# A change to a kernel

A Trainium2 kernel in raw Bass. Each change is traced through the code before it is run; then its result is given, and at the end why.

## The inputs

From the reference program:

~~~python
D_MODEL = 1024
BATCH = 1
SEQ = 256
DEPTH = 2
DEC_BATCH = 8
DEC_SEQ = 8
PAST_LEN = 2048
PAGE_SIZE = 128
N_PAIRS = DEPTH // 2
D_A = D_MODEL // 2
CONV_A = 31
D_INNER = D_MODEL
SSM_HEADDIM = 64
SSM_HEADS = D_INNER // SSM_HEADDIM
SSM_GROUPS = 2
SSM_STATE = 128
SSM_CONV = 4
CONV_DIM = D_INNER + 2 * SSM_GROUPS * SSM_STATE
SSD_CHUNK = 128
HEAD_DIM = 64
N_HEADS = (D_MODEL // 2) // HEAD_DIM
N_KV = 2
ROT_DIM = HEAD_DIM // 4
ROPE_THETA = 500000.0
IDX_HEADS = 4
IDX_DIM = 64
TOPK_MAX = 256
Q_BLOCK = 128
D_D = D_MODEL // 2
CONV_D = 3
D_FF = 2816
N_EXPERTS = 8
TOP_K = 2
EPS = 1e-6
NEG = -1e30
E_SPLIT = [D_A, D_A, D_INNER, CONV_DIM, SSM_HEADS]
O_SPLIT = [N_HEADS * HEAD_DIM, N_KV * HEAD_DIM, N_KV * HEAD_DIM, IDX_HEADS * IDX_DIM, IDX_DIM, IDX_HEADS, D_D, D_D, D_D]
E_IN = sum(E_SPLIT)
O_IN = sum(O_SPLIT)
E_MIX = D_A + D_INNER
O_MIX = N_HEADS * HEAD_DIM + D_D
kernel_name = 'hybrid_conformer_ssd_dsa_decoder_step'
F32 = jnp.float32
~~~

The reference program's inputs, by name, type and shape:

~~~text
x_prompt: float32 [1, 256, 1024]
x_sample: float32 [8, 8, 1024]
state_conv_a: float32 [1, 8, 30, 512]
state_ssm: float32 [1, 8, 16, 64, 128]
state_conv_b: float32 [1, 8, 3, 1536]
cache_k: float32 [1, 160, 128, 2, 64]
cache_v: float32 [1, 160, 128, 2, 64]
cache_kidx: float32 [1, 160, 128, 64]
state_conv_d: float32 [1, 8, 2, 512]
page_table: int32 [8, 16]
e_norm_mix: float32 [1, 1024]
e_w_in: float32 [1, 1024, 3600]
e_conv_a_w: float32 [1, 31, 512]
e_conv_a_b: float32 [1, 512]
e_ln_a_g: float32 [1, 512]
e_ln_a_b: float32 [1, 512]
e_conv_b_w: float32 [1, 4, 1536]
e_conv_b_b: float32 [1, 1536]
e_dt_bias: float32 [1, 16]
e_a_log: float32 [1, 16]
e_d_skip: float32 [1, 16]
e_ssm_norm: float32 [1, 1024]
e_w_out: float32 [1, 1536, 1024]
e_norm_ffn: float32 [1, 1024]
e_w_gate: float32 [1, 1024, 2816]
e_w_up: float32 [1, 1024, 2816]
e_w_down: float32 [1, 2816, 1024]
o_norm_mix: float32 [1, 1024]
o_w_in: float32 [1, 1024, 2628]
o_q_norm: float32 [1, 64]
o_k_norm: float32 [1, 64]
o_kidx_g: float32 [1, 64]
o_kidx_b: float32 [1, 64]
o_conv_d_w: float32 [1, 3, 512]
o_w_out: float32 [1, 1024, 1024]
o_norm_ffn: float32 [1, 1024]
o_w_router: float32 [1, 1024, 8]
o_b_router: float32 [1, 8]
o_we_gate: float32 [1, 8, 1024, 2816]
o_we_up: float32 [1, 8, 1024, 2816]
o_we_down: float32 [1, 8, 2816, 1024]
~~~

## The kernel

This version passes the check below. Parts that the changes do not touch are left out, as marked.

~~~python
from contextlib import ExitStack
import concourse.bass as bass
from concourse import mybir
from concourse.alu_op_type import AluOpType as ALU
F32 = mybir.dt.float32
F32R = mybir.dt.float32r
I32 = mybir.dt.int32
U32 = mybir.dt.uint32
ACT = mybir.ActivationFunctionType
AX = mybir.AxisListType.X
ds = bass.ds
P = 128
WORDS = 53184
KEPT = 34437
D = 1024
KD = D // P
SEQ = 256
NB = 8
NT = 8
NS = NB * NT
T = SEQ + NS
TILES = [(0, 0, P), (1, P, P), (2, 2 * P, NS)]
DA = 512
CA = DA // P
# ... lines 25 to 34 left out
NE = 8
PAST = 2048
PAGE = 128
N_POOL = 160
NPG = PAST // PAGE
# ... lines 40 to 49 left out
HD = 64
# ... lines 51 to 103 left out
NRING = 7
# ... lines 105 to 128 left out
class Own:
    def __init__(self, eng, semaphore):
        self.eng, self.semaphore, self.n = eng, semaphore, 0
    def mark(self, ins):
        ins.then_inc(self.semaphore, 1)
        self.n += 1
    def wait(self, behind=0):
        if self.n > behind:
            self.eng.wait_ge(self.semaphore, self.n - behind)
    def link(self, ins):
        self.mark(ins)
        self.wait()
def step_program(nc, inp, out):
    with ExitStack() as ctx:
# ... lines 143 to 154 left out
        psum = ctx.enter_context(nc.psum_tensor("psum", [P, 8 * 512], F32))
        sems = {}
        def sem(name):
            if name not in sems:
                sems[name] = ctx.enter_context(nc.semaphore(name))
            return sems[name]
        where = [FIXED]
        def at(off, *dims):
            n = 1
            for d in dims:
                n *= d
            if off >= KEPT:
                v = zone[:, off - KEPT:off - KEPT + n]
            else:
                assert off + n <= KEPT
                v = arena[:, off:off + n]
            if len(dims) == 2:
                v = v.rearrange("p (a b) -> p a b", a=dims[0])
            elif len(dims) == 3:
                v = v.rearrange("p (a b c) -> p a b c", a=dims[0], b=dims[1])
            elif len(dims) == 4:
                v = v.rearrange("p (a b c d) -> p a b c d", a=dims[0], b=dims[1], c=dims[2])
            return v
# ... lines 178 to 200 left out
        def bank(i, *dims):
            v = psum[:, 512 * i:512 * i + 512]
            if dims:
                n = 1
                for d in dims:
                    n *= d
                v = psum[:, 512 * i:512 * i + n]
                if len(dims) == 2:
                    v = v.rearrange("p (a b) -> p a b", a=dims[0])
                elif len(dims) == 3:
                    v = v.rearrange("p (a b c) -> p a b c", a=dims[0], b=dims[1])
            return v
        const = new(NCONST)
        K = {n: const[:, o:o + w] for n, (o, w) in CONST.items()}
        ident = K["ident"]
# ... lines 216 to 233 left out
        pages = new(P)
        ss = new(3)
        ms = new(3)
        rstd = new(3)
        FREE = where[0]
# ... lines 239 to 331 left out
        v_new = new(NB, P)
# ... lines 333 to 336 left out
        HALF_B = where[0]
# ... lines 338 to 340 left out
        REP = where[0]
# ... lines 342 to 347 left out
        mx, nmx, sums, rsum = new(8), new(8), new(8), new(8)
# ... lines 349 to 367 left out
        assert MIX1 + KD * T + KEYS <= HALF_B
        relu_p = at(ZB + 3 * 1092, 4, SEQ)
        sc_p = at(ZB + 3 * 1092 + 4 * SEQ, 2, SEQ)
        KIDX = NPG * HD
        KIDX_AT = [RING + NSLOT0 * STEP + KIDX * b if b < 6 else HEAD_ROW + KIDX * (b - 6) for b in range(NB)]
        kidx = [at(o, NPG, HD) for o in KIDX_AT]
        kidxT = [at(o, NPG // 2, P) for o in KIDX_AT]
# ... lines 375 to 380 left out
        V_SLOT = [9, 11, 1, 2, 4, 5, 13, 14]
        OUT_SLOT = [(10, 6), (12, 7)]
        PAIRS = [2, 3, 1, 0]
        TURNS_K = [2, 3, 1, 0]
# ... lines 385 to 387 left out
        k_pages = [at(kv_slot(n), NPG, P) for n in K_SLOT]
        k_T = [at(kv_slot(n), PAST) for n in K_SLOT]
        v_pages = [at(kv_slot(n), NPG, P) for n in V_SLOT]
# ... lines 391 to 396 stand in the diff
        probs_p = at(B3, 8, SEQ)
        probs_pT = at(HT, 8, 2, P)
        PIECES0 = [3, 3, 3, 2, 0, 0]
        def ring(n):
            return RING + PIECE * ((n + 1) % NRING)
        HI_AT = [RING + PIECE * (NRING + i) for i in range(3)]
        where[0] = FREE
        x_hi, x_lo = at_parts(where[0], 3, D), at_parts(where[0] + 3 * D, 3, D)
        where[0] += 6 * D
        H_AT = [RING + PIECE * (NRING + 3), where[0]]
# ... lines 407 to 413 stand in the diff
        HI_AT.append(where[0])
        where[0] += PIECE
        gain3 = at(ZB + KEYS + 2 * PAST, D)
# ... lines 417 to 419 left out
        logits, routed, gate, rank = new(3, NE), new(3, NE), new(3, NE), new(3, NE)
        top, first, second = new(3, 8), new(3, NE), new(3, NE)
        top_i = new(3, 8).bitcast(U32)
        top_f = new(3, 8)
        counts, more, before = new(NE), [new(NE) for _ in range(NBLOCK - 1)], new(NE)
        upto = [new(16), new(16)]
        over_e, over_at, over_rank = new(NOVER + 1), new(NOVER), new(3, 1)
        over_i = new(NOVER + 1).bitcast(I32)
        gap, e_gap, g_one, g_two = new(3), new(3), new(3), new(3)
        assert where[0] <= ZB + KEYS + 2 * PAST
        MAIN, TURN = pieces_of(NE), pieces_of(1)
        assert len(MAIN) == NE * A_TURN and len(TURN) == A_TURN and A_TURN % NRING == 0
# ... lines 432 to 439 left out
        GATE, UP, DOWN, TURNS = 0, 2, 4, 6
        LANDED = [("weights0", 48 * 4), ("weights1", 48 * 3), ("weights2", 48 * 4)] + \
# ... lines 442 to 450 left out
        def ring_sem(i):
            return sem(LANDED[(i + 1) % NRING][0])
        def ring_landed(i):
            return LANDED[(i + 1) % NRING][1] + 16 * (i // NRING + 1)
# ... lines 455 to 458 left out
        PIECE1_COLS = {p: cols for p, _, cols in pieces1}
        def piece1(p):
            return at(RING + PIECE1_AT[p], KD, PIECE1_COLS[p])
# ... lines 462 to 468 stand in the diff
        CUM, CB, AROW, STATES, RESULTS, CARRIED = 3, 4, (0, 1), (5, 6), (2, 7), (3, 4)
        MIX = {(0, 0): (5, 0), (0, 1): (6, 0), (0, 2): (2, 0), (1, 2): (2, NS), (1, 0): (7, 0), (1, 1): (3, 0)}
        CARRY = [(0, 2, 0), (0, 2, 1), (0, 2, 2), (1, 0, 0), (1, 0, 1), (1, 0, 2), (1, 1, 0), (1, 1, 1)]
        def values_sem(b):
            return sem(VALUES[b // 2][0])
        def values_in(q):
            return sem(VALUES[q][0]), VALUES[q][1] + 2 * 16 * NPG
        KEY_PARTS = [(0, 0, 512), (0, 512, 512), (1, 0, 512), (1, 512, 512), (1, PAST // 2, NT)]
# ... lines 477 to 515 left out
        def _(sp):
# ... lines 517 to 521 left out
            sp.dma_start(const, inp["constants"]).then_inc(sem("const_in"), 16)
            def load_piece0(n):
                name, k0, nk, c0, nc_ = pieces0[n]
# ... lines 525 to 564 left out
            ids = [sp.alloc_register(f"page_{u}") for u in range(4)]
            def load_pages(b, buffer, name):
                with sp.Fori(0, NPG // 4) as j4:
                    sp.load(ids, pages.bitcast(I32)[0:1, ds(j4 * 4 + b * NPG, 4)])
                    for u in range(4):
                        page = sp.snap(ids[u], min_val=0, max_val=N_POOL - 1)
                        src = inp[name][0, ds(page, 1)]
                        src = src.rearrange("a p d -> p a d" if name == "cache_kidx" else "a p g d -> p a (g d)")
                        sp.dma_start(buffer[b][:, ds(j4 * 4 + u, 1), :], src).then_inc(sem(f"pages_in{b // 2}"), 16)
            sp.wait_ge(sem("const_in"), 32)
            for j in range(NSTEP):
                if j < NSLOT0:
                    if j == 1:
                        sp.wait_ge(sem("h_stored0"), 64)
# ... lines 579 to 584 left out
            for (p, c0, nc_), (signal, last) in zip(pieces1, (("ff_used", 10), ("ff_used", 10), ("ff_used", 11), ("ff_used", 11),
                                                              ("ff_used", 11), ("tok_mm", 6))):
                sp.wait_ge(sem(signal), last)
                sp.dma_start(piece1(p), inp["o_w_in"][0, :, c0:c0 + nc_].rearrange("(k p) n -> p k n", p=P)
                             ).then_inc(sem(f"piece{p}"), 16)
            for q in PAIRS:
# ... lines 591 to 599 left out
            for part in (1, 0):
                for h in range(2):
                    w = inp["o_w_out"][0, :, 512 * h:512 * h + 512]
                    dst = out_piece(h, part)
                    if part:
                        sp.dma_start(dst, w[512:, :].rearrange("(k p) n -> p k n", p=P)).then_inc(sem("out0"), 16)
                        continue
                    sp.wait_ge(sem("s_kept"), 2 * h + 2)
# ... lines 608 to 613 stand in the diff
                name = {"G": "o_we_gate", "U": "o_we_up", "D": "o_we_down"}[kind]
                w = inp[name][0, e:e + 1] if isinstance(e, int) else inp[name][0, ds(e, 1)]
                if kind == "D":
                    r0 = 1024 * c + 256 * q
                    w = w[:, r0:r0 + 256, :]
# ... lines 619 to 623 left out
            for i, (kind, e, c, q, _, _) in enumerate(MAIN):
                if i == 0:
                    sp.wait_ge(sem("pv_mm"), 6)
                elif i == 2:
                    sp.wait_ge(sem("nmx_ready"), 4)
                elif i >= NRING:
                    sp.wait_ge(sem("piece_used"), i - NRING + 1)
                if i == NRING - 1:
                    sp.wait_ge(*reached("x3_lo_p_ready"))
                load_piece(i, kind, c, q, e)
            def overflow(w):
                e = sp.value_load(over_i[0:1, ds(w, 1)], min_val=0, max_val=NE - 1)
                base = (w + NE) * A_TURN
                for i, (kind, _, c, q, _, _) in enumerate(TURN):
# ... lines 638 to 649 stand in the diff
                pool.dma_start(dst, src).then_inc(sem(signal), 16)
            pr = param_rows
            load(pr[0:31, 0:512], inp["e_conv_a_w"][0], "params_in")
            load(pr[31:32, 0:512], inp["e_conv_a_b"], "params_in")
            load(pr[32:33, 0:512], inp["e_ln_a_g"], "params_in")
            load(pr[33:34, 0:512], inp["e_ln_a_b"], "params_in")
            load(pr[34:37, 0:512], inp["o_conv_d_w"][0], "params_in")
            load(pr[0:4, 512:2048], inp["e_conv_b_w"][0], "params_in")
            load(pr[4:5, 512:2048], inp["e_conv_b_b"], "params_in")
            for i, n in enumerate(("e_norm_mix", "e_norm_ffn", "e_ssm_norm", "o_norm_mix", "o_norm_ffn")):
                load(pr[i:i + 1, 2048:3072], inp[n], "params_in")
            sa = inp["state_conv_a"][0].rearrange("(h b) t c -> h (b t) c", h=2)
            for h in range(2):
                load(state_a[0:120, h, :], sa[h], "states_in")
            load(state_b[0:24, :], inp["state_conv_b"][0].rearrange("b t c -> (b t) c"), "states_in")
            def rsqrt(dst, src, n, count):
                pool.wait_ge(sem("ms_ready"), count)
                pool.tensor_tensor(dst, src, K["half"][:, 0:1].to_broadcast([P, n]) if n > 3 else K["half"][:, 0:n],
                                   ALU.pow).then_inc(sem("rstd_ready"), 1)
            pool.wait_ge(sem("const_in"), 32)
            rsqrt(rstd, ms, 3, 1)
            for n in rows:
                load(rows[n], inp[n][0].partition_broadcast(P), "rows_in")
            load(w_dt, inp["e_w_in"][0, :, E_IN - NH:E_IN].rearrange("(k p) n -> p k n", p=P), "rows_in")
            load(w_router, inp["o_w_router"][0].rearrange("(k p) n -> p k n", p=P), "rows_in")
            load(out["s_conv_a"][0, :, 0:WA - 1 - NT, :], inp["state_conv_a"][0, :, NT:WA - 1, :], "tails_stored")
# ... lines 676 to 702 left out
            ids = [pool.alloc_register(f"value_page_{u}") for u in range(4)]
            def load_values(b):
                with pool.Fori(0, NPG // 4) as j4:
                    pool.load(ids, pages.bitcast(I32)[0:1, ds(j4 * 4 + b * NPG, 4)])
                    for u in range(4):
                        page = pool.snap(ids[u], min_val=0, max_val=N_POOL - 1)
                        pool.dma_start(v_pages[b][:, ds(j4 * 4 + u, 1), :],
                                       inp["cache_v"][0, ds(page, 1)].rearrange("a p g d -> p a (g d)")
                                       ).then_inc(values_sem(b), 16)
            for count, columns in ((1, ((1024, 1088, "kidx"),)), (3, ((512, 640, "k"), (640, 768, "v")))):
                pool.wait_ge(sem("rot_ready"), count)
                for i, t0, n in TILES:
                    for a, b, name in columns:
# ... lines 716 to 720 left out
                        load(dst, tok[0:n, i, a:b], "kv_stored")
                if count == 1:
                    rsqrt(qk_rs, qk_ms, 30, 8)
            pool.wait_ge(sem("cg_mm"), CA)
            load_values(4)
            load_values(5)
            pool.wait_ge(sem("rotT_mm"), 8)
            pool.wait_ge(sem("kv_stored"), 16 * 9)
            load_values(6)
            load_values(7)
            pool.wait_ge(*reached("conv_d_ready"))
            pool.wait_ge(sem("tails1_mm"), 2)
            for b in range(NB):
                load(v_new[0:NT, b, :], v_tok[b * NT:b * NT + NT, 2, :], "v_new_in")
            pool.wait_ge(sem("tails1_ready"), 2)
            load(out["p_conv_d"][0, 0], tail_dp[0:2, :], "tails1_stored")
            load(out["s_conv_d"][0].rearrange("b t c -> (b t) c"), tail_ds[0:16, :], "tails1_stored")
            pool.wait_ge(sem("scores_mm"), 3)
# ... lines 739 to 751 stand in the diff
            pool.wait_ge(sem("kv_stored"), 16 * 9)
            pool.wait_ge(sem("tails1_stored"), 32)
        @block.scalar
        def _(act):
            own = Own(act, sem("act_step"))
            def norm(k, xn=xn):
                for i, t0, n in TILES:
                    act.activation(xn[0:n, i, :], x[0:n, i, :], ACT.Square,
                                   accum_out=ss[0:n, i:i + 1]).then_inc(sem("ss_ready"), 1)
# ... lines 761 to 824 left out
            act.activation(neg_a, neg_a, ACT.Copy, scale=-1.0).then_inc(*reaches("neg_a_ready"))
            act.wait_ge(*reached("dt_abs_ready"))
            own.link(act.activation(dt_log, dt_abs, ACT.Exp, scale=-1.0))
            act.activation(dt_log, dt_log, ACT.Ln, bias=1.0).then_inc(*reaches("dt_log_ready"))
# ... lines 829 to 837 left out
            act.wait_ge(sem("tails_stored"), 16 * 12)
# ... lines 839 to 850 left out
            act.activation(decs, bank(CUM)[:, 448:512].rearrange("p (c b) -> p c b", c=KD), ACT.Exp).then_inc(*reaches("decs_ready"))
# ... lines 852 to 865 left out
            def group_squares(i):
                n = TILES[i][2]
                act.wait_ge(sem("y_ready"), i + 1)
                for g in range(2):
                    act.activation(unused[0:n, 8 * g:8 * g + 8, :], y[i][0:n, 8 * g:8 * g + 8, :], ACT.Square,
                                   accum_out=gs[0:n, g:g + 1]).then_inc(sem("gs_ready"), 1)
# ... lines 872 to 877 left out
            for c in range(CA):
                act.activation(mixT[:, c, :], ua[:, c, :], ACT.Silu, scale=vecA[:, c, 32:33],
                               bias=vecA[:, c, 33:34]).then_inc(sem("ya_ready"), 1)
# ... lines 881 to 890 left out
            act.wait_ge(sem("p_ssm_stored"), 16)
            act.wait_ge(sem("x_ready"), 6)
# ... lines 893 to 927 left out
            act.wait_ge(sem("x_ready"), 12)
# ... lines 929 to 944 left out
            act.activation(w_idx, tok[:, :, 1088:1092], ACT.Copy,
                           scale=4 ** -0.5 * HD ** -0.5).then_inc(sem("v_ready"), 1)
# ... lines 947 to 1000 left out
            def keep_scores(q):
                act.wait_ge(sem("scores_mm"), PAIRS.index(q) + 1)
# ... lines 1003 to 1005 left out
            def exp_prompt(i):
                act.wait_ge(sem("nmx_p_ready"), i + 1)
                for h in range(8):
                    ins = act.activation(probs_p[:, h, :], probs_p[:, h, :], ACT.Exp, bias=nmx[:, h:h + 1],
                                         scale=HD ** -0.5, accum_out=sums[:, h:h + 1])
# ... lines 1011 to 1042 left out
            exp_prompt(1)
            keep_scores(3)
            turn_prompt(1)
            keep_scores(1)
# ... lines 1047 to 1054 stand in the diff
                many, last = probsT[q % 2]
                for g in range(5):
                    act.wait_ge(sem("pt_mm"), 5 * q + g + 1)
                    if g < 4:
                        copy(many[:, 4 * g:4 * g + 4, :], bank(TURNED[g % 2], 4, P), "pt_ready")
                    else:
                        copy(last[0:NT, :], bank(TURNED[0])[0:NT, 0:P], "pt_ready")
            for q in range(NB // 2):
                exp_pair(q)
                turn_pair(q)
# ... lines 1065 to 1072 stand in the diff
                act.activation(x_hi[:, i, :], xn3[i], ACT.Copy).then_inc(sem("x3_hi"), 1)
            act.wait_ge(sem("x_ready"), 20)
            squares3(2)
            def piece_hi(i, base, laps, kind, c):
# ... lines 1077 to 1083 left out
            def gathered(n, pair, k, width_):
                act.wait_ge(*behind("gather_mm", n + 1))
                src = bank(TURNS + (k + 1) % 2, 2, width_)
                act.activation(moe_h[pair % 2][:, :, k, 0:width_], src, ACT.Copy).then_inc(sem("h_ready"), 1)
# ... lines 1088 to 1090 left out
            def after_piece(i, used, n, main, e, kind, c, q, last, follows):
                if kind == "G" and last:
# ... lines 1093 to 1096 left out
                if kind == "D" and c == 2 and last:
                    act.wait_ge(sem("piece_used"), used + i + 1)
                    act.activation(moe_y[:, 0], banks(DOWN, D), ACT.Copy).then_inc(sem("y_hi"), 1)
                if last and follows and follows[0] == "T":
                    e_, c_ = follows[1:]
# ... lines 1102 to 1107 stand in the diff
                piece_hi(i, None, 0, MAIN[i][0], MAIN[i][2])
            act.wait_ge(*reached("gap_ready"))
            act.activation(e_gap, gap, ACT.Exp).then_inc(*reaches("e_gap_ready"))
            for k in range(KD):
                gathered(k, 0, k, 256)
            def gather_next(e, k):
                if e % 2 and e < NE - 1:
                    gathered(8 * (e // 2 + 1) + k, e // 2 + 1, k, 256)
            for i, (kind, e, c, q, last, follows) in enumerate(MAIN):
                gathers = kind == "D" and c == 1
                if gathers:
# ... lines 1119 to 1121 left out
                    if last:
# ... lines 1123 to 1125 left out
                if gathers and not last:
                    gather_next(e, 2 * q + 1)
                after_piece(i, 0, e, True, e, kind, c, q, last, follows)
            def overflow(w):
                n = w + NE
                for k in range(KD):
                    gathered(w * KD + (NE // 2 * KD + k), 0, k, P)
# ... lines 1133 to 1141 left out
        def _(pe):
            def mm(dst, w, m, start, stop):
                return pe.matmul(dst, w, m, start=start, stop=stop)
            def norm(k, xn=xn):
                for i, t0, n in TILES:
                    pe.wait_ge(sem("xn_ready"), 3 * k + i + 1)
                    for g in range(2):
# ... lines 1149 to 1151 left out
                        ins.then_inc(sem("xnT_mm"), 1)
# ... lines 1153 to 1253 left out
            for i, t0, n in TILES:
                tri = K["tri_p"] if i < 2 else K["tri_s"][0:64, :]
                last = ones if i < 2 else K["last_s"][0:64, :]
# ... lines 1257 to 1281 left out
            def exponents(i):
                n = TILES[i][2]
                mask = mask_r if i < 2 else mask_s_r[0:NS, :]
# ... lines 1285 to 1399 left out
            def mix_out(i, halves):
                t0, n = TILES[i][1:]
                for at_, k in enumerate([4, 5, 6, 7, 0, 1, 2, 3, 8, 9, 10, 11]):
                    for h in halves:
                        b_, r0 = MIX[h, i]
# ... lines 1405 to 1431 left out
            for m in range(CHUNKS + 1):
                if m < CHUNKS:
                    pe.wait_ge(sem("split_lo"), split_at("gu", m))
                    for i, b_, signal in ((0, 6, "ff_gate_mm"), (1, 7, "ff_up_mm")):
                        if m:
                            pe.wait_ge(sem("ff_silu" if b_ == 6 else "ff_ready"), m)
# ... lines 1438 to 1458 left out
            def turn_kidx(rows_):
                for b in rows_:
                    if b % 2 == 0:
                        pe.wait_ge(sem(f"pages_in{b // 2}"), 2 * 16 * NPG)
# ... lines 1463 to 1529 left out
            for g in range(2):
                for odd in range(2):
                    if g:
                        pe.wait_ge(sem("relu_s_ready"), odd + 1)
                    for b in range(4 * g, 4 * g + 4):
                        r0, h0 = 32 * (b % 4), 64 * odd
# ... lines 1536 to 1552 left out
            def turn_group(q, n):
                b, g = 2 * q + n // 4, n % 4
                at_ = 8 * TURNS_K.index(q) + n
                if n == 0:
                    pe.wait_ge(sem(f"pages_in{q}"), 4 * 16 * NPG)
                if at_ >= 2:
                    pe.wait_ge(sem("kT_ready"), at_ - 1)
# ... lines 1560 to 1565 left out
            def scores(q):
                n = PAIRS.index(q)
                pe.wait_ge(sem("kT_ready"), 8 * TURNS_K.index(q) + 8)
                pair = [(b, 64 * (b % 2)) for b in (2 * q, 2 * q + 1)]
# ... lines 1570 to 1619 left out
            for i, t0, n in TILES:
                ins = pe.transpose(bank(7)[:, t0:t0 + n], tok[0:n, i, 512:640], ident[0:n, 0:n])
# ... lines 1622 to 1630 left out
            for c in range(CA):
                ins = pe.transpose(bank(6)[0:2, c * P:(c + 1) * P], cd_p[:, c, SEQ:SEQ + 2], ident)
            ins.then_inc(sem("tails1_mm"), 1)
            for c in range(CA):
                ins = pe.transpose(bank(7)[0:16, c * P:(c + 1) * P], cd_last[:, c, :], ident)
# ... lines 1636 to 1642 left out
            scores_prompt(1)
            turn_prompt(0)
            pe.wait_ge(sem("s_p_taken"), 2)
            scores(3)
# ... lines 1647 to 1656 stand in the diff
            def out_sample(part):
                t0 = TILES[2][1]
                for k in range(CA):
                    for h in range(2):
                        ins = mm(bank(4)[NS * h:NS * h + NS, :], mix1T[:, CA * part + k, t0:t0 + NS], out_piece(h, part)[:, k, :],
                                 k == 0, k == CA - 1)
                        if k == CA - 1:
                            ins.then_inc(sem("out1_mm"), 1)
            def mask(q):
                if q:
                    pe.wait_ge(sem("nmx_ready"), q)
                for c, (u, lo, w) in enumerate(KEY_PARTS[:4]):
                    half = slice(NS * u, NS * u + NS)
# ... lines 1670 to 1676 stand in the diff
                    for c in range(4 if g < 4 else 1):
                        w = P if g < 4 else NT
                        k0 = (4 * g + c) * P
                        ins = pe.transpose(bank(TURNED[g % 2])[0:w, c * P:(c + 1) * P], probs[q % 2][:, k0:k0 + w], ident)
                    ins.then_inc(sem("pt_mm"), 1)
            def weigh_pair(q):
# ... lines 1683 to 1698 stand in the diff
                for g in range(2):
                    for c in range(4):
                        ins = pe.transpose(bank(2 * i + g, 4, n)[:, c, :], xn3[i][0:n, (4 * g + c) * P:(4 * g + c + 1) * P], ident[0:n, 0:n])
                    ins.then_inc(sem("xnT_mm"), 1)
            def logits_of(i):
                n = TILES[i][2]
                pe.wait_ge(sem("hT_ready"), 18 + 2 * i + 2)
                for k in range(KD):
                    ins = mm(bank(6)[0:n, NE * i:NE * i + NE], hT3(i, k // 4)[:, k % 4, :], w_router[:, k, :], k == 0, k == KD - 1)
# ... lines 1708 to 1713 left out
            for q in range(NB // 2):
                mm(bank(7)[:, NT * q:NT * q + NT], rep_mask[half, q, :], bias_s[half, lo:lo + w], True, True)
            mask(0)
            pe.wait_ge(sem("out0"), 32)
            pe.wait_ge(sem("pt_prompt_ready"), 8)
            out_sample(1)
            mask(1)
# ... lines 1721 to 1751 stand in the diff
            pe.wait_ge(*reached("routed_ready"))
            for i, t0, n in TILES:
                for j in range(i + 1):
                    nj = TILES[j][2]
                    ins = mm(bank(7)[0:n, NE * i:NE * i + NE], (ones if j < i else K["tri_p"])[0:nj, 0:n],
                             routed[0:nj, j, :], j == 0, j == i)
            for j in range(3):
                nj = TILES[j][2]
                ins = mm(bank(7)[:, 3 * NE:4 * NE], ones[0:nj, :], routed[0:nj, j, :], j == 0, j == 2)
            ins.then_inc(*reaches("rank_mm"))
            def gather(p, k, width_):
                b_ = bank(TURNS + (k + 1) % 2, 2, width_)
                for part, src in enumerate((x_hi, x_lo)):
                    for i in range(3):
                        ins = mm(b_[:, part, :], src[:, i, k * P:(k + 1) * P], sel[p % 2][:, i, 0:width_], i == 0, i == 2)
                ins.then_inc(behind("gather_mm"), 1)
            def turn_sel(e):
                for i, t0, rows_ in TILES:
                    ins = pe.transpose(bank(TURNS)[:, t0:t0 + rows_],
                                       sel[e // 2 % 2][0:rows_, i, P * (e % 2):P * (e % 2) + P].bitcast(F32), ident[0:rows_, 0:rows_])
                ins.then_inc(sem("selT_mm"), 1)
            def back(e, g, b_):
                i, h = g // 2, g % 2
                t0, rows_ = TILES[i][1:]
                for part in range(2):
                    ins = mm(bank(b_)[0:rows_, :], selT[e % 2][:, t0:t0 + rows_], moe_y[:, part, 512 * h:512 * h + 512],
                             part == 0, part == 1)
                ins.then_inc(behind("back_mm"), 1)
            def experts(pieces, order, used, main, n_of):
                i = 0
                for kind, e, c in order:
                    n = n_of(e)
                    earlier = not main or n + c > 0
                    if kind == "T":
                        pe.wait_ge(*behind("ff_made", n * 3 + c + 1))
                        if main and c == 1 and e:
                            pe.wait_ge(sem("back_added"), 6 * n)
# ... lines 1789 to 1806 left out
                    while i < len(pieces) and pieces[i][0:3] == (kind, e, c):
# ... lines 1808 to 1811 left out
                        for u in range(2):
# ... lines 1813 to 1818 left out
                            else:
                                at_ = P * (e % 2)
# ... lines 1821 to 1828 left out
                            if main and u == 1 and e and g is not None:
                                if g >= 2:
                                    pe.wait_ge(sem("back_added"), 6 * (n - 1) + g - 1)
# ... lines 1832 to 1858 left out
            def overflow(w):
                n = w + NE
                pe.wait_ge(sem("back_added"), n * 6)
                pe.wait_ge(sem("sel_ready"), w + (NE // 2 + 1))
                for k in range(KD):
                    if k >= 2:
                        pe.wait_ge(sem("h_ready"), w * KD + (NE // 2 * KD + k - 1))
                    gather(0, k, P)
                pe.wait_ge(sem("h_ready"), w * KD + (NE // 2 * KD + KD))
# ... lines 1868 to 1873 left out
        def _(dve):
            own = Own(dve, sem("dve_step"))
            def norm(k, gain, xn=xn):
                dve.wait_ge(sem("ss_ready"), 3 * (k + 1))
                dve.tensor_scalar(ms, ss, 1.0 / D, EPS, ALU.mult, ALU.add).then_inc(sem("ms_ready"), 1)
                dve.wait_ge(sem("rstd_ready"), RSTD[k])
# ... lines 1880 to 1884 left out
                for i, t0, n in TILES:
                    for g in range(2):
                        dve.wait_ge(sem("xnT_mm"), 6 * k + 2 * i + g + 1)
# ... lines 1888 to 1902 left out
            def conv(dst_p, dst_s, src_p, src_s, taps, bias, width, signal):
                for j in range(width):
                    for dst, src in ((dst_p, src_p[:, j:j + SEQ]), (dst_s, src_s[:, :, j:j + NT])):
                        if j:
                            own.wait(1)
# ... lines 1908 to 1917 left out
            for c in range(CA):
                own.wait()
# ... lines 1920 to 1925 left out
            def steps():
# ... lines 1927 to 1933 left out
            def variance():
# ... lines 1935 to 1937 left out
                own.wait()
# ... lines 1939 to 1947 left out
            def running_sums():
                own.mark(dve.memset(at_parts(CUM_AT, 3 * P)[0:48, :].bitcast(F32), 0.0))
                own.wait()
# ... lines 1951 to 1955 left out
                own.wait()
# ... lines 1957 to 1962 left out
            within = {3: steps, 4: centre, 9: variance, 10: running_sums, 11: diagonal}
# ... lines 1964 to 1992 left out
            def gated(i):
                n = TILES[i][2]
                dve.wait_ge(sem("y_mm"), i + 1)
                if i:
# ... lines 1997 to 2001 left out
                    for g in range(2):
                        r0 = NS * g if i == 2 else 0
# ... lines 2004 to 2006 left out
                    own.wait()
# ... lines 2008 to 2027 left out
            def normed(i):
                n = TILES[i][2]
                dve.wait_ge(sem("rstd_ready"), 2 + i)
# ... lines 2031 to 2097 left out
            def add_mixed(count, h, i):
                n = TILES[i][2]
                b_, r0 = MIX[h, i]
                dve.wait_ge(sem("mix_out_mm"), count)
                v = x[0:n, i, 512 * h:512 * h + 512]
                dve.tensor_tensor(v, v, bank(b_)[r0:r0 + n, :], ALU.add).then_inc(sem("x_ready"), 1)
# ... lines 2104 to 2119 left out
            def split_lo(kind, m):
                dve.wait_ge(sem("split_hi"), split_at(kind, m))
                parts_ = to_split(kind, m)
# ... lines 2123 to 2125 left out
                if kind == "down" and m % 2:
                    dve.wait_ge(sem("split_lo"), split_at(kind, m))
                    dve.sem_inc(sem("ff_used"), 1)
# ... lines 2129 to 2156 left out
            own.wait()
# ... lines 2158 to 2164 left out
            dve.tensor_tensor(ki, ki, ki_s.unsqueeze(2).to_broadcast([P, 3, HD]), ALU.subtract).then_inc(*reaches("ki_centred"))
            dve.wait_ge(*reached("ki_squared"))
            own.link(dve.reduce_sum(ki_v, rope_t[0].rearrange("p a b c -> p a (b c)")[:, :, 0:64], AX))
            dve.tensor_scalar(ki_ms, ki_v, 1.0 / HD, EPS, ALU.mult, ALU.add).then_inc(sem("ms_ready"), 1)
            def rotate(a, heads, count):
# ... lines 2170 to 2177 left out
                own.wait()
                own.mark(dve.tensor_tensor(one, t[0], t[1], ALU.subtract))
                own.mark(dve.tensor_tensor(two, t[2], t[3], ALU.add))
                own.wait()
                dve.sem_inc(sem("rot_ready"), 1)
            dve.wait_ge(sem("rstd_ready"), 7)
# ... lines 2184 to 2192 left out
            own.wait()
            dve.sem_inc(sem("rot_ready"), 1)
# ... lines 2195 to 2209 left out
            for i in range(2):
# ... lines 2211 to 2213 left out
                for h in range(1, 4):
                    own.mark(dve.scalar_tensor_tensor(v, relu_p[:, h, :], w_idx[:, i, h:h + 1], v, ALU.mult, ALU.add))
                    own.wait()
# ... lines 2217 to 2237 left out
            def qk_sums():
                dve.wait_ge(*reached("qk_squared"))
                own.link(dve.reduce_sum(qk_ss, squares1.rearrange("p a (h d) -> p (a h) d", d=HD), AX))
                dve.tensor_scalar(qk_ms, qk_ss, 1.0 / HD, EPS, ALU.mult, ALU.add).then_inc(sem("ms_ready"), 1)
            def qk_rotate():
                dve.wait_ge(sem("rstd_ready"), 8)
# ... lines 2244 to 2246 left out
                own.wait()
# ... lines 2248 to 2251 left out
                own.wait()
# ... lines 2253 to 2286 left out
            def prompt_max(i):
# ... lines 2288 to 2294 left out
                dve.reduce_max(mx, probs_p, AX).then_inc(sem("s_p_taken"), 1)
                dve.wait_ge(sem("s_p_taken"), i + 1)
                dve.tensor_scalar(nmx, mx, -HD ** -0.5, None, ALU.mult).then_inc(sem("nmx_p_ready"), 1)
            def prompt_probs(i):
                dve.wait_ge(sem("exp_p_ready"), i + 1)
                dve.reciprocal(rsum, sums).then_inc(sem("rsum_p_ready"), 1)
            def choose_halves(between):
                rounds = TOPS // 8
                for n in range(rounds):
                    at_ = 2 * n if n < rounds // 2 else 2 * (rounds - 1 - n) + 1
# ... lines 2305 to 2310 left out
            def join_halves():
# ... lines 2312 to 2317 left out
                own.wait()
# ... lines 2319 to 2323 left out
                own.wait()
# ... lines 2325 to 2330 left out
                own.wait()
# ... lines 2332 to 2338 left out
            def add_out(n, i, h, b_):
                rows_ = TILES[i][2]
                r0 = NS * h if i == 2 else 0
                dve.wait_ge(sem("out1_mm"), n)
                v = x[0:rows_, i, 512 * h:512 * h + 512]
                dve.tensor_tensor(v, v, bank(b_)[r0:r0 + rows_, :], ALU.add).then_inc(sem("x_ready"), 1)
            def mask_scores(q):
                p = probs[q % 2]
                dve.wait_ge(sem("masked_mm"), q + 1)
                dve.wait_ge(sem("s_kept"), 8)
                if q >= 2:
                    dve.wait_ge(sem("pt_mm"), 5 * (q - 1))
                if q == 0:
                    v = s_new.rearrange("p a b -> p (a b)")
                    own.link(dve.tensor_tensor(v, v, bank(7)[:, 0:4 * NT], ALU.add))
# ... lines 2354 to 2390 stand in the diff
            def normed3(i):
                n = TILES[i][2]
                dve.scalar_tensor_tensor(xn3[i][0:n, :], x[0:n, i, :], rstd[0:n, i:i + 1], gain3[0:n, :],
                                         ALU.mult, ALU.mult).then_inc(sem("xn_ready"), 1)
            def turned_x(i):
                n = TILES[i][2]
# ... lines 2397 to 2422 stand in the diff
            dve.wait_ge(sem("x3_hi"), 3)
            dve.tensor_tensor(x_lo[:, 2, :], xn3[2], x_hi[:, 2, :].bitcast(F32), ALU.subtract).then_inc(*reaches("x3_lo_ready"))
            dve.wait_ge(*reached("logits_mm"))
            b_r = rows["o_b_router"]
            own.mark(dve.tensor_tensor(logits[:, 0:2], bank(6)[:, 0:16].rearrange("p (a b) -> p a b", a=2),
                                       b_r.unsqueeze(1).to_broadcast([P, 2, NE]), ALU.add))
            own.mark(dve.tensor_tensor(logits[0:NS, 2], bank(6)[0:NS, 16:24], b_r[0:NS], ALU.add))
            own.wait()
            for i in range(3):
                own.mark(dve.max(top[:, i, :], logits[:, i, :]))
            own.wait()
            for i in range(3):
                own.mark(dve.max_index(top_i[:, i, :], top[:, i, :], logits[:, i, :]))
            own.wait()
            own.link(dve.tensor_copy(top_f, top_i))
            for i in range(3):
                for k, a in ((0, first), (1, second)):
                    own.mark(dve.tensor_scalar(a[:, i, :], K["slots"][:, 0:NE], top_f[:, i, k:k + 1], None, ALU.is_equal))
            own.wait()
# ... lines 2442 to 2447 left out
            own.wait()
            own.link(dve.tensor_copy(counts, bank(7)[:, 3 * NE:4 * NE]))
# ... lines 2450 to 2472 left out
            own.wait()
# ... lines 2474 to 2479 left out
            own.wait()
# ... lines 2481 to 2487 left out
            for w in range(NOVER):
                own.mark(dve.tensor_scalar(before, total, float(w), 0.0, ALU.is_le, ALU.add, accum_out=over_e[:, w:w + 1]))
                own.wait()
                own.mark(dve.tensor_tensor(before, before, more[0], ALU.mult))
                own.wait()
# ... lines 2493 to 2497 left out
            def added(n, g, b_, weight):
# ... lines 2499 to 2502 left out
                dve.scalar_tensor_tensor(v, bank(b_)[0:rows_, :], weight(i)[0:rows_], v, ALU.mult, ALU.add
                                         ).then_inc(sem("back_added"), 1)
# ... lines 2505 to 2536 left out
            def overflow(w):
# ... lines 2538 to 2542 left out
                fill(0, 0, lambda i: over_rank[:, i, :], lambda i: routed[:, i, ds(e_, 1)]).then_inc(sem("sel_ready"), 1)
# ... lines 2544 to 2562 left out
def kernel(**inputs):
# ... lines 2564 to 2570 left out
    inp = {n: nc.dram_tensor(n, a.shape, mybir.dt.from_np(a.dtype), kind="ExternalInput").ap()
# ... lines 2572 to 2576 left out
~~~

## The check

Each version is built for the chip and then run in the instruction-level simulator with its race detector on. The run must end, and the outputs must be finite and agree with the reference within bounds. A version can fail by a data race, a semaphore race, a deadlock, NaN or inf, wrong values, a read of memory that it has not written, or a refusal by the build. The simulator fills memory that was never written with NaN and refuses most reads of bytes that still belong to an earlier tile.

## Change 1, to the kernel above

~~~diff
--- before.py
+++ after.py
@@ -391,6 +391,7 @@
         s_kept = [at(kv_slot(n), PAST) for n in S_SLOT]
         probs = [at(B3, KEYS), at(FREE, KEYS)]
         LAST16 = ZB + KEYS + 2 * PAST + 2 * DA
+        weighed = at(REP + 4 * P, P)
         assert LAST16 + P <= WORDS
         probsT = [(at(HT, NPG, P), at(HT + PAST, P)), (at(kv_slot(8), NPG, P), at(LAST16, P))]
         bg = at(MIX1, CA, T)
@@ -407,7 +408,7 @@
         where[0] += 2 * KD * 256
         moe_h = [at_parts(o, 2, KD, 256) for o in H_AT]
         xn3 = [at(RING, D), at(RING + D, D), at(where[0] + 2 * D, D)]
-        HT3 = [FREE + 2064, HALF_B]
+        HT3 = [FREE + 2 * D, HALF_B]
         moe_silu, moe_ff = new(1024), new(1024)
         turned = at_parts(where[0], 2, 1024)
         where[0] += 2 * 1024
@@ -462,7 +463,7 @@
         def out_piece(h, part):
             return at(kv_slot(OUT_SLOT[h][part]), CA, 512)
         RSTD = [1, 5, 6, 9]
-        VALUES = [("h_stored0", 64), ("h_stored1", 64), ("p_ssm_stored", 16), ("tails_stored", 192)]
+        VALUES = [("h_old0", 32), ("h_stored1", 64), ("p_ssm_stored", 16), ("tails_stored", 192)]
         def hT3(i, g):
             return at(HT3[g], 4, 2 * P)[:, :, P * i:P * i + P] if i < 2 else at(HT + 4 * NS * g, 4, NS)
         KV, QI, DIN, TURN2, TURNED = (3, 4, 0), (5, 6, 1), 3, (4, 5), (5, 6)
@@ -608,6 +609,15 @@
                     for g in range(2):
                         sp.dma_start(dst[64 * g:64 * g + 64, :, :],
                                      w[256 * g:256 * g + 256, :].rearrange("(r d) n -> d r n", d=HD)).then_inc(sem("out1"), 16)
+            for b in range(2):
+                sp.wait_ge(sem("nmx_ready"), b + 1)
+                with sp.Fori(0, NPG // 4) as j4:
+                    sp.load(ids, pages.bitcast(I32)[0:1, ds(j4 * 4 + b * NPG, 4)])
+                    for u in range(4):
+                        page = sp.snap(ids[u], min_val=0, max_val=N_POOL - 1)
+                        sp.dma_start(v_pages[b][:, ds(j4 * 4 + u, 1), :],
+                                     inp["cache_v"][0, ds(page, 1)].rearrange("a p g d -> p a (g d)")
+                                     ).then_inc(values_sem(b), 16)
             sp.wait_ge(sem("tails1_stored"), 32)
             sp.dma_start(gain3, inp["o_norm_ffn"][0].partition_broadcast(P)).then_inc(sem(LANDED[NRING][0]), 16)
             def load_piece(i, kind, c, q, e):
@@ -638,12 +648,6 @@
                     sp.wait_ge(sem("piece_used"), base + max(0, i - NRING + 1))
                     load_piece(i, kind, c, q, e)
             while_overflow(sp, overflow)
-            sp.wait_ge(sem("overflow_added"), 1)
-            for i, t0, n in TILES:
-                sp.wait_ge(sem("back_added"), 6 * NE - 4 + 2 * i)
-                sp.dma_start(out["y_prompt"][0, t0:t0 + n, :] if i < 2 else out["y_sample"].rearrange("b t d -> (b t) d"),
-                             x[0:n, i, :]).then_inc(sem("y_stored"), 16)
-            sp.wait_ge(sem("y_stored"), 48)
         @block.gpsimd
         def _(pool):
             def load(dst, src, signal):
@@ -739,13 +743,13 @@
             load_values(2)
             pool.wait_ge(sem("scores_mm"), 4)
             load_values(3)
-            for b in range(2):
-                pool.wait_ge(sem("nmx_ready"), b + 1)
-                load_values(b)
-            rsqrt(rstd[:, 0:2], ms[:, 0:2], 2, 9)
-            rsqrt(rstd[:, 2:3], ms[:, 2:3], 1, 10)
+            for i in range(3):
+                rsqrt(rstd[:, i:i + 1], ms[:, i:i + 1], 1, 9 + i)
+            pool.wait_ge(sem("back_added"), 6 * NE)
             while_overflow(pool, lambda w: pool.wait_ge(sem("back_added"), w * 6 + 6 * NE + 6))
-            pool.sem_inc(sem("overflow_added"), 1)
+            load(out["y_prompt"][0].rearrange("(a p) d -> p a d", p=P), x[:, 0:2, :], "y_stored")
+            load(out["y_sample"].rearrange("b t d -> (b t) d"), x[0:64, 2, :], "y_stored")
+            pool.wait_ge(sem("y_stored"), 32)
             pool.wait_ge(sem("h_stored0"), 64)
             pool.wait_ge(sem("h_stored1"), 64)
             pool.wait_ge(sem("tails_stored"), 16 * 12)
@@ -1047,8 +1051,8 @@
             keep_scores(0)
             def exp_pair(q):
                 act.wait_ge(sem("nmx_ready"), q + 1)
-                act.activation(probs[q % 2], probs[q % 2], ACT.Exp, bias=nmx[:, 0:1], scale=HD ** -0.5,
-                               accum_out=sums[:, 0:1]).then_inc(sem("exp_ready"), 1)
+                act.activation(probs[q % 2], probs[q % 2], ACT.Exp, bias=nmx[:, q:q + 1], scale=HD ** -0.5,
+                               accum_out=sums[:, q:q + 1]).then_inc(sem("exp_ready"), 1)
             def turn_pair(q):
                 if q >= 2:
                     act.wait_ge(sem("pv_mm"), 2 * q - 2)
@@ -1065,8 +1069,8 @@
             def squares3(i):
                 n = TILES[i][2]
                 act.activation(xn3[i][0:n, :], x[0:n, i, :], ACT.Square, accum_out=ss[0:n, i:i + 1]).then_inc(sem("ss_ready"), 1)
-            act.wait_ge(sem("x_ready"), 18)
             for i in range(2):
+                act.wait_ge(sem("x_ready"), 16 + 2 * i)
                 squares3(i)
             for i in range(2):
                 act.wait_ge(sem("xn_ready"), 9 + i + 1)
@@ -1102,6 +1106,7 @@
                     act.wait_ge(*behind("turned", (n + (e_ - e)) * 3 + c_ + 1))
                     act.activation(turned[:, 0, 0:COLS[c_]], banks(TURNS, COLS[c_]), ACT.Copy).then_inc(sem("turned_hi"), 1)
             act.wait_ge(sem("xn_ready"), 12)
+            act.wait_ge(sem("xnT_mm"), 23)
             act.activation(x_hi[:, 2, :], xn3[2], ACT.Copy).then_inc(sem("x3_hi"), 1)
             act.wait_ge(sem("out1_mm"), 8)
             for i in range(NHI):
@@ -1647,10 +1652,12 @@
             turn_prompt(1)
             scores(1)
             scores(0)
-            def out_part(i, h, b_, parts_):
+            def out_part(i, h, b_, within=lambda: None, after=CA):
                 t0, n = TILES[i][1:]
-                steps = [(part, k) for part in parts_ for k in range(CA)]
+                steps = [(part, k) for part in range(2) for k in range(CA)]
                 for at_, (part, k) in enumerate(steps):
+                    if at_ == after:
+                        within()
                     ins = mm(bank(b_)[0:n, :], mix1T[:, CA * part + k, t0:t0 + n], out_piece(h, part)[:, k, :],
                              at_ == 0, at_ == len(steps) - 1)
                 ins.then_inc(sem("out1_mm"), 1)
@@ -1670,7 +1677,7 @@
                     ins = mm(bank(c)[:, 0:w], rep_mask[half, PAIRS[q], :], bias_s[half, lo:lo + w], True, True)
                 ins.then_inc(sem("masked_mm"), 1)
             def turn_pair(q):
-                pe.wait_ge(sem("probs_ready"), q + 1)
+                pe.wait_ge(sem("exp_ready"), q + 1)
                 for g in range(5):
                     if 5 * q + g >= 2:
                         pe.wait_ge(sem("pt_ready"), 5 * q + g - 1 if g else 5 * q)
@@ -1683,16 +1690,22 @@
                 many, last = probsT[q % 2]
                 pe.wait_ge(sem("pt_ready"), 5 * q + 5)
                 if q:
-                    pe.wait_ge(sem("att_s_ready"), 4 * q)
+                    pe.wait_ge(sem("weighed_ready"), q)
                 else:
                     pe.wait_ge(sem("v_new_in"), 16 * NB)
                 pe.wait_ge(*values_in(PAIRS[q]))
-                for b in (2 * PAIRS[q], 2 * PAIRS[q] + 1):
-                    r0 = 64 * (b % 2)
-                    for j in range(NPG):
-                        mm(bank(7)[:, r0:r0 + 64], v_pages[b][:, j, :], many[:, j, r0:r0 + 64], j == 0, False)
-                    mm(bank(7)[:, r0:r0 + 64], v_new[0:NT, b, :], last[0:NT, r0:r0 + 64], False, True
+                pair = [(b, 64 * (b % 2)) for b in (2 * PAIRS[q], 2 * PAIRS[q] + 1)]
+                for j in range(NPG):
+                    for b, r0 in pair:
+                        mm(bank(7)[r0:r0 + 64, 0:P], many[:, j, r0:r0 + 64], v_pages[b][:, j, :], j == 0, False)
+                for b, r0 in pair:
+                    mm(bank(7)[r0:r0 + 64, 0:P], last[0:NT, r0:r0 + 64], v_new[0:NT, b, :], False, True
                        ).then_inc(sem("pv_mm"), 1)
+            def turn_weighed(q):
+                pe.wait_ge(sem("weighed_ready"), q + 1)
+                if q:
+                    pe.wait_ge(sem("att_s_ready"), 4 * q)
+                pe.transpose(bank(7)[:, P:2 * P], weighed, ident).then_inc(sem("weighedT_mm"), 1)
             def turn_x(i):
                 n = TILES[i][2]
                 pe.wait_ge(sem("xn_ready"), 9 + i + 1)
@@ -1721,31 +1734,33 @@
             pe.wait_ge(sem("out1"), 64)
             pe.wait_ge(sem("att_ready"), 2)
             pe.wait_ge(sem("x_ready"), 14)
-            out_part(0, 0, 4, (0, 1))
+            out_part(0, 0, 4)
             turn_pair(0)
-            out_part(0, 1, 7, (0, 1))
+            out_part(0, 1, 7)
             turn_pair(1)
             mask(2)
             pe.wait_ge(sem("x_ready"), 16)
             weigh_pair(0)
-            out_part(1, 0, 4, (0, 1))
+            out_part(1, 0, 4, lambda: mask(3), 2)
+            turn_weighed(0)
             turn_pair(2)
-            mask(3)
             weigh_pair(1)
+            turn_pair(3)
+            turn_weighed(1)
+            weigh_pair(2)
             pe.wait_ge(sem("x_ready"), 17)
-            out_part(1, 1, 4, (0, 1))
-            turn_pair(3)
-            weigh_pair(2)
+            out_part(1, 1, 4, lambda: turn_weighed(2))
+            weigh_pair(3)
             pe.wait_ge(sem("nmx_ready"), 4)
             turn_x(0)
+            turn_weighed(3)
             turn_x(1)
-            weigh_pair(3)
+            pe.wait_ge(sem("att_s_ready"), 16)
+            pe.wait_ge(sem("x_ready"), 18)
+            out_sample(0)
             pe.wait_ge(sem("pt_ready"), 20)
             logits_of(0)
             logits_of(1)
-            pe.wait_ge(sem("att_s_ready"), 16)
-            pe.wait_ge(sem("x_ready"), 18)
-            out_sample(0)
             pe.wait_ge(sem("x_ready"), 20)
             turn_x(2)
             logits_of(2).then_inc(*reaches("logits_mm"))
@@ -2354,37 +2369,40 @@
                 own.mark(dve.tensor_tensor(p[:, 0:PAST], s_kept[PAIRS[q]], psum[:, 0:PAST], ALU.add))
                 own.mark(dve.tensor_copy(p[:, PAST:], s_new[:, PAIRS[q], :]))
                 own.wait()
-                own.link(dve.reduce_max(mx[:, 0:1], p, AX))
-                dve.tensor_scalar(nmx[:, 0:1], mx[:, 0:1], -HD ** -0.5, None, ALU.mult).then_inc(sem("nmx_ready"), 1)
+                own.link(dve.reduce_max(mx[:, q:q + 1], p, AX))
+                dve.tensor_scalar(nmx[:, q:q + 1], mx[:, q:q + 1], -HD ** -0.5, None, ALU.mult).then_inc(sem("nmx_ready"), 1)
             def share(q):
                 dve.wait_ge(sem("exp_ready"), q + 1)
-                own.link(dve.reciprocal(rsum[:, 0:1], sums[:, 0:1]))
-                dve.tensor_scalar(probs[q % 2], probs[q % 2], rsum[:, 0:1], None, ALU.mult).then_inc(sem("probs_ready"), 1)
+                own.link(dve.reciprocal(rsum[:, q:q + 1], sums[:, q:q + 1]))
+                if q:
+                    dve.wait_ge(sem("weighedT_mm"), q)
+                dve.wait_ge(sem("pv_mm"), 2 * q + 2)
+                dve.tensor_scalar(weighed, bank(7)[:, 0:P], rsum[:, q:q + 1], None, ALU.mult).then_inc(sem("weighed_ready"), 1)
             def attended(q):
-                dve.wait_ge(sem("pv_mm"), 2 * q + 2)
+                dve.wait_ge(sem("weighedT_mm"), q + 1)
                 for b in range(2):
                     for g in range(2):
                         t0 = SEQ + NT * (2 * PAIRS[q] + b)
+                        c0 = P + 64 * b + 32 * g
                         dve.tensor_copy(mix1T[64 * g:64 * g + 64, 0:4, t0:t0 + NT],
-                                        bank(7)[64 * g:64 * g + 64, 64 * b + 32 * g:64 * b + 32 * g + 32].rearrange("p (r t) -> p r t", r=4)
+                                        bank(7)[64 * g:64 * g + 64, c0:c0 + 32].rearrange("p (r t) -> p r t", r=4)
                                         ).then_inc(sem("att_s_ready"), 1)
             mask_scores(0)
             add_out(1, 2, 0, 4)
             add_out(2, 2, 1, 4)
-            share(0)
             mask_scores(1)
             add_out(3, 0, 0, 4)
-            share(1)
             add_out(4, 0, 1, 7)
             mask_scores(2)
+            share(0)
+            mask_scores(3)
+            add_out(5, 1, 0, 4)
             attended(0)
+            share(1)
+            attended(1)
             share(2)
-            add_out(5, 1, 0, 4)
-            mask_scores(3)
-            attended(1)
-            share(3)
+            attended(2)
             add_out(6, 1, 1, 4)
-            attended(2)
             def mean_squares(a, b):
                 dve.wait_ge(sem("ss_ready"), 9 + b)
                 dve.tensor_scalar(ms[:, a:b], ss[:, a:b], 1.0 / D, EPS, ALU.mult, ALU.add).then_inc(sem("ms_ready"), 1)
@@ -2397,26 +2415,28 @@
                 for g in range(2):
                     dve.wait_ge(sem("xnT_mm"), 18 + 2 * i + g + 1)
                     dve.tensor_copy(hT3(i, g), bank(2 * i + g, 4, n)).then_inc(sem("hT_ready"), 1)
-            mean_squares(0, 2)
-            dve.wait_ge(sem("rstd_ready"), RSTD[3])
-            dve.wait_ge(sem(LANDED[NRING][0]), LANDED[NRING][1] + 16)
             for i in range(2):
+                mean_squares(i, i + 1)
+                if i:
+                    share(3)
+                dve.wait_ge(sem("rstd_ready"), RSTD[3] + i)
+                if i == 0:
+                    dve.wait_ge(sem(LANDED[NRING][0]), LANDED[NRING][1] + 16)
                 normed3(i)
+            attended(3)
             for i in range(2):
                 turned_x(i)
-            attended(3)
             for a in (logits, routed, gate, rank):
                 own.mark(dve.memset(a.rearrange("p a b -> p (a b)"), 0.0))
-            own.wait()
+            own.mark(dve.memset(xn3[2][NS:P, :], 0.0))
             for h in range(2):
                 add_out(7 + h, 2, h, 4)
-            own.mark(dve.memset(xn3[2][NS:P, :], 0.0))
             dve.wait_ge(sem("x3_hi"), 2)
             for i in range(2):
                 ins = dve.tensor_tensor(x_lo[:, i, :], xn3[i], x_hi[:, i, :].bitcast(F32), ALU.subtract)
             ins.then_inc(*reaches("x3_lo_p_ready"))
             mean_squares(2, 3)
-            dve.wait_ge(sem("rstd_ready"), RSTD[3] + 1)
+            dve.wait_ge(sem("rstd_ready"), RSTD[3] + 2)
             own.wait()
             normed3(2)
             turned_x(2)
~~~

### Trace

1. Hunks in order.
- `weighed = at(REP + 4 * P, P)`: new 128-word SBUF view.
- `HT3[0]` moves from FREE+2064 to FREE+2048.
- `VALUES[0]` becomes `("h_old0", 32)`.
- sp gains the loads of `v_pages[0]` and `v_pages[1]` and loses the y stores.
- pool loses those loads, makes three rsqrt calls, waits for `back_added` and stores y.
- act: `nmx` and `sums` by column q; `squares3(i)` waits for `x_ready` 16+2i; a wait for `xnT_mm` 23 is added.
- pe: `out_part` takes `within`; `turn_pair` waits for `exp_ready`; `weigh_pair` writes bank 7 cols 0:128; `turn_weighed` writes bank 7 cols 128:256; the order changes.
- dve: `share` normalizes bank 7 into `weighed`; `attended` reads bank 7 cols 128:256; the order changes.

2. `HT3[0]` covers FREE+2048..3072, which is exactly `x_hi[:, 2]`. Can act overwrite it while logits read it? The added `act.wait_ge(sem("xnT_mm"), 23)` needs `turn_x(2)`, which pe issues after `logits_of(1)`. The Trainium skill's TensorE page says matmuls complete in program order, so the reads are over. `x_lo[:, 0]` starts at FREE+3072 and no longer overlaps, which matters because `add_out(7..8)` no longer follows the logits. The start of `HT3[0]` also lies over the tail of `probs[1]`; its last reader, `turn_pair(3)`, precedes `turn_x(0)`, for which `turned_x(0)` waits. This closes.

3. Value loads by sp: `values_in(0)` is 32 + 2*16*16 = 544. Each b makes 16 DMAs of 16, so two give 512 on top of 32. The users of `h_old0` are in left-out lines. The loads wait for `nmx_ready` 1 and 2, as pool did. Those come from `mask_scores(0)` and `mask_scores(1)`, which do not need sp's later `gain3` load. No cycle here.

4. Pieces: load 0 waits for `pv_mm` 6, load 2 for `nmx_ready` 4. Now `mask(3)` runs inside `out_part(1,0)` after two of eight steps, so `nmx_ready` 4 can come before the reads of out slot 6 end. Can a later piece overwrite that slot? sp has already passed `pv_mm` 6, from `weigh_pair(2)`, which pe issues after the whole of `out_part(1,0)`. That closes it.

5. `rstd_ready`: pool raises it to 9, 10, 11 with `ms_ready` 9, 10, 11; dve waits for `RSTD[3] + i` = 9, 10, then 11. The counts agree. `squares3(0)` waits for `x_ready` 16: 12 plus `add_out` 1 to 4, and the third and fourth are tile 0's two halves. `squares3(1)` waits for 18, after `add_out` 5 and 6. Right tiles.

6. Deadlock, followed by q.
- pe `turn_weighed(0)` needs `share(0)`, which needs `pv_mm` 2 from the earlier `weigh_pair(0)`.
- `mask(3)` needs `nmx_ready` 3, from `mask_scores(2)`, which dve runs before `share(0)`.
- act's `turn_pair(3)` needs `pv_mm` 4; `weigh_pair(1)` is issued before pe's `turn_pair(3)`.
- `turn_weighed(2)` needs `share(2)`, which follows `attended(1)`; its `weighedT_mm` 2 is already issued.
- `share(3)` needs `pv_mm` 8, given before `turn_x(0)`; `turn_weighed(3)` follows `turn_x(0)`, whose `xn_ready` 10 dve gives before `share(3)`.
- `out_sample(0)` needs `att_s_ready` 16, from `attended(3)`, which needs `weighedT_mm` 4, issued earlier.
No cycle.

7. Layout of the weighting: `many[:, j, r0:r0 + 64]` is stationary [128, 64] and `v_pages[b][:, j, :]` moving [128, 128]; the output is partitions r0..r0+63 with 128 columns. The two batches lie in different quadrants, so both may start a group in the bank. The transpose gives columns 64b + 32g + (r, t), and `c0 = P + 64 * b + 32 * g` matches. Dividing after the product is equivalent. Values agree.

8. Bank 7 is now shared by pe and dve. Its accesses for q = 0 and 1, as issued:
- pe `weigh_pair(0)`: cols 0:128, `pv_mm` 2.
- dve `share(0)`: reads cols 0:128, `weighed_ready` 1.
- pe `turn_weighed(0)`: waits for `weighed_ready` 1, writes cols 128:256, `weighedT_mm` 1.
- dve `attended(0)`: waits for `weighedT_mm` 1, reads cols 128:256 on partitions 0:64 and 64:128, four copies, `att_s_ready` 4.
- pe `weigh_pair(1)`: writes cols 0:128 on all partitions.
Does anything hold `weigh_pair(1)` until `attended(0)` has read? Before, it waited for `att_s_ready` 4*q. Now the line is `pe.wait_ge(sem("weighed_ready"), q)`, that is 1, met by `share(0)`. Its other waits are `pt_ready` 10 and the page values.

9. Could an indirect wait order the two? Between `turn_weighed(0)` and `weigh_pair(1)` pe runs only `turn_pair(2)`: it waits for `exp_ready` 3 and `pt_ready` up to about 13, all from act, whose `exp_pair(2)` needs `nmx_ready` 3 and whose `turn_pair(2)` needs `pv_mm` 2. None follows `attended(0)`. On dve `attended(0)` comes after `add_out(5, 1, 0, 4)`, which waits only for `out1_mm` 5, and the next dve wait on pe is `pv_mm` 4 in `share(1)`, after `attended(0)`. So the pair is unordered in both directions.

10. Do disjoint columns excuse it? The Trainium skill's PSUM page says two engines on one bank and 32-partition quadrant collide whether or not their columns differ, and asks for guarding by bank × quadrant. Both touch all four quadrants of bank 7. It repeats: `weigh_pair(2)` waits for `weighed_ready` 2 beside `attended(1)`, and `weigh_pair(3)` for `weighed_ready` 3 beside `attended(2)`. `turn_weighed(q)` does wait for `att_s_ready`, but it runs after `weigh_pair(q)`.

11. Remaining places. Bank 4: `out_part(1,1)` waits for `x_ready` 17 and `out_sample(0)` for 18. Banks 0 to 3: `mask(3)` waits for `nmx_ready` 3 and `turn_x(0)` for 4. Banks 5 and 6: logits wait for `pt_ready` 20. `weighed` is rewritten by `share(1)` after `weighedT_mm` 1, so the transpose has read it. What else lies at REP+512 is in left-out lines. The removed `own.wait()` after the memsets is covered by the later one before `normed3(2)`.

12. Weighing: counts, waits and arithmetic hold, and no cycle appears. The fault is bank 7, where `weigh_pair(q)` for q of 1 and above lost its wait on `att_s_ready` and writes the bank that `attended(q - 1)` reads, with no ordering. The columns differ, so the values would survive a check by address alone, which leaves some chance of passing. Forecast: the race detector reports a PSUM bank conflict between the weighting matmul and the copy out of bank 7.

Verdict before the run: it fails with a data race (chance of passing: 14 in 100).

### Result

The version failed with a data race.

~~~text
PsumBankConflict: PSUM bank conflict (core 0): PE WRITE(psum) and the earlier DVE READ(psum) both use PSUM bank 7, partitions 0-31, and nothing orders them: the earlier instruction is DVE instruction #982 and engine PE is only synchronized with DVE instructions through #974.
Prior Instruction I-15750 : DVE TensorCopy out=[dt.float32@zone_set+3496:[[18747, 64], [320, 4], [1, 8]]] in=[dt.float32@psum_set+3776:[[4096, 64], [1, 32]]]  update:S[att_s_ready]++1
Current Instruction I-8652 :  PE Matmult wait:S[tails_stored]>=704 out=[dt.float32@psum_set+3584:[[4096, 64], [1, 128]]] in=[dt.float32@zone_set+13399:[[18747, 128], [1, 128]], dt.float32@arena_set+16384:[[34437, 128], [1, 64]]] start_tensor_calc=True stop_tensor_calc=False tile_size=(128, 64) tile_position=(0, 0) 
Prior Instruction Traceback:
  File
~~~

## Trying a fix

Steps 8 to 10 found it: the PE write at 3584 starts `weigh_pair(1)` (`tails_stored` 704), while the DVE read at 3776, column 192, is `attended(0)`'s copy for b=1, g=0. Waiting for `att_s_ready` 4*q orders each pair and implies the replaced `weighed_ready` wait.

~~~diff
--- before.py
+++ after.py
@@ -1691,5 +1691,5 @@
                 pe.wait_ge(sem("pt_ready"), 5 * q + 5)
                 if q:
-                    pe.wait_ge(sem("weighed_ready"), q)
+                    pe.wait_ge(sem("att_s_ready"), 4 * q)
                 else:
                     pe.wait_ge(sem("v_new_in"), 16 * NB)
~~~

The count 4*q is reached by the last copy of `attended(q - 1)`, which itself follows `share(q - 1)` and `turn_weighed(q - 1)`, so bank 7 is free. Each `attended(q - 1)` needs only matmuls issued before `weigh_pair(q)`, hence no cycle. No semaphore total changes. What remains is a hidden fault after this point, such as the contents of `REP + 4 * P` or the other users of `h_old0`, which stand in left-out lines. A pass is likely. Chance of passing: 83 in 100.

The patched version passed the check.

The run confirms that `att_s_ready` 4 * q orders bank 7 without a deadlock; the patched version was not run on a chip. The patch cures the fault for q of 1, 2 and 3 and keeps the rest of the change. It gives up the overlap of `weigh_pair(q)` with `attended(q - 1)`. The same wait in `turn_weighed`, which runs after `weigh_pair(q)`, is now redundant; removing it was not tested.

## Why change 1 failed

The rule, from the message and the Trainium skill's PSUM page: two engines may not use one bank and quadrant unordered; separate columns do not help. Before the change, `weigh_pair(q)` waited for `att_s_ready` 4 * q, which kept each product out of bank 7 until the previous one had been copied out.

On a chip. It would be harmed whenever the accesses overlap: the PSUM page gives status 1004 and wrong data. Not run there.

The trace in hindsight. The cause forecast is the one reported. Step 8 decided it, asking what holds `weigh_pair(1)` until `attended(0)` has read; steps 9 and 10 excluded an indirect wait and the excuse of disjoint columns.

Step 9 has one false phrase: "the next dve wait on pe is `pv_mm` 4 in `share(1)`". Before that, `share(1)` waits for `weighedT_mm` 1, which `attended(0)` has already waited for, so the conclusion stands.

Step 10's pairs with `weigh_pair(2)` and `weigh_pair(3)` follow from the code; the run of the change stopped at the first. The patched version orders them too.

The result settles step 12's doubt: the checker goes by bank and partitions. Step 4 tested slot 6 only; the other slots, like the bytes at REP + 512 in step 11, rest on left-out lines, though the patched version passed with them as they are.

To carry over. When a change puts a second product into a PSUM bank and replaces a wait, check that each later matmul into that bank is ordered, by its own wait or through others, after another engine's last read of either product on the 32-partition quadrants that it writes, whatever the columns.
